# A change to a kernel

A Trainium2 kernel in raw Bass. Each change is traced through the code before it is run; then its result is given, and at the end why.

## The inputs

From the reference program:

~~~python
D_MODEL = 1024
BATCH = 1
SEQ = 128
DEPTH = 1
DEC_BATCH = 1
DEC_SEQ = 1024
PAST_LEN = 128
GRID_W = 64
RWKV_HEADS = 8
RWKV_HEAD_DIM = 64
RWKV_WIDTH = RWKV_HEADS * RWKV_HEAD_DIM
DECAY_LORA = 64
ICLR_LORA = 64
GATE_LORA = 128
N_DIRS = 2
FOURIER_GROUPS = 4
FOURIER_GROUP_DIM = 128
FOURIER_WIDTH = FOURIER_GROUPS * FOURIER_GROUP_DIM
N_BRANCHES = 2
D_FF = 2816
N_MOD = 9
NORM_EPS = 1e-6
GN_EPS = 64e-5
OFF_WD = 3 * RWKV_WIDTH
OFF_AD = OFF_WD + N_DIRS * DECAY_LORA
OFF_GD = OFF_AD + N_DIRS * ICLR_LORA
OFF_F = OFF_GD + GATE_LORA
OFF_GATE = OFF_F + FOURIER_WIDTH
PROJ_W = OFF_GATE + N_BRANCHES * D_MODEL
kernel_name = "hybrid_rwkv7_fnet_macaron_diffusion_step"
_drawn_inputs = setup_inputs
def setup_inputs(seed: int = 0) -> dict:
    key = jax.random.key(seed)
    ks = iter(jax.random.split(key, 40))
    nrm = lambda shape, s: jax.random.normal(next(ks), shape, jnp.float32) * s
    L, D = DEPTH, D_MODEL
    st_shape = (DEC_BATCH, DEPTH, RWKV_HEADS, RWKV_HEAD_DIM, RWKV_HEAD_DIM)
    conv = nrm((L, 3, 3 * RWKV_WIDTH), 0.2)
    conv = conv.at[:, 1].add(1.0)
    return {
        "x_prompt": nrm((BATCH, SEQ, D), 1.0),
        "x_sample": nrm((DEC_BATCH, DEC_SEQ, D), 1.0),
        "state_rwkv_fwd": nrm(st_shape, 0.5),
        "state_rwkv_bwd": nrm(st_shape, 0.5),
        "c": nrm((DEC_BATCH, D), 1.0),
        "c_ctx": nrm((D,), 1.0),
        "ada_w": nrm((L, D, N_MOD * D), 0.5 * D ** -0.5),
        "ada_b": nrm((L, N_MOD * D), 0.01),
        "norm_w": 1.0 + nrm((L, 3, D), 0.02),
        "ffn1_w13": nrm((L, D, 2 * D_FF), D ** -0.5),
        "ffn1_w2": nrm((L, D_FF, D), D_FF ** -0.5),
        "ffn2_w13": nrm((L, D, 2 * D_FF), D ** -0.5),
        "ffn2_w2": nrm((L, D_FF, D), D_FF ** -0.5),
        "w_in": nrm((L, D, PROJ_W), D ** -0.5),
        "gate_b": nrm((L, N_BRANCHES, D), 0.1),
        "conv_rkv": conv,
        "w0": nrm((L, N_DIRS, RWKV_WIDTH), 2.0) - 2.0,
        "w_up": nrm((L, N_DIRS, DECAY_LORA, RWKV_WIDTH), 0.5 * DECAY_LORA ** -0.5),
        "a0": nrm((L, N_DIRS, RWKV_WIDTH), 0.5),
        "a_up": nrm((L, N_DIRS, ICLR_LORA, RWKV_WIDTH), 0.5 * ICLR_LORA ** -0.5),
        "g_up": nrm((L, GATE_LORA, RWKV_WIDTH), GATE_LORA ** -0.5),
        "k_k": 0.85 + nrm((L, RWKV_WIDTH), 0.1),
        "k_a": 1.0 + nrm((L, RWKV_WIDTH), 0.1),
        "r_k": nrm((L, RWKV_HEADS, RWKV_HEAD_DIM), 0.1),
        "lnx_w": 1.0 + nrm((L, RWKV_WIDTH), 0.02),
        "lnx_b": nrm((L, RWKV_WIDTH), 0.02),
        "w_o_rwkv": nrm((L, RWKV_WIDTH, D), RWKV_WIDTH ** -0.5),
        "w_fourier": nrm((L, FOURIER_WIDTH, D), FOURIER_WIDTH ** -0.5),
        "w_out": nrm((L, D, D), D ** -0.5),
        "final_norm": 1.0 + nrm((D,), 0.02),
    }
def setup_inputs(seed=0):
    import zlib
    import numpy as np
    out = dict(_drawn_inputs(seed))
    spreads = {}
    factors = {'state_rwkv_fwd': 8.0,
     'state_rwkv_bwd': 8.0,
     'gate_b': 7.455,
     'lnx_w': 8.0,
     'lnx_b': 8.0,
     'final_norm': 2.932}
    for name, (base, spread) in spreads.items():
        noise = np.random.default_rng([zlib.crc32(name.encode()), seed]).standard_normal(out[name].shape)
        drawn = base * np.exp(spread * noise) if base else spread * noise
        out[name] = __import__('jax').numpy.asarray(drawn.astype(out[name].dtype))
    for name, factor in factors.items():
        out[name] = (out[name] * factor).astype(out[name].dtype)
    return out
~~~

## The kernel

This version passes the check below. Parts that the changes do not touch are left out, as marked.

~~~python
from contextlib import ExitStack, contextmanager
import numpy as np
import concourse.bass as bass
from concourse import mybir
ALU = mybir.AluOpType
ACT = mybir.ActivationFunctionType
F32 = mybir.dt.float32
F32R = mybir.dt.float32r
P = 128
D = 1024
KT = D // P
T_CTX = 128
T_LAT = 1024
T = T_CTX + T_LAT
CH = 384
NC = T // CH
F_TILES = 2816 // P
HEADS, HD = 8, 64
W = HEADS * HD
CT = W // P
CK = 64
# ... lines 22 to 26 left out
GN_EPS = 64e-5
DECAY_SCALE = float(np.exp(-0.5))
J_WD, J_AD, J_GD, J_F, J_GATE = 12, 13, 14, 15, 19
# ... lines 30 to 42 left out
class Kit:
    def __init__(self, nc, ctx, dram):
        self.nc, self.ctx, self.dram = nc, ctx, dram
        self.banks = [ctx.enter_context(nc.psum_tensor(f"bank{b}", [P, 512], F32)) for b in range(8)]
# ... lines 47 to 49 left out
        self.scale = self.resident("scale", [P, 3, KT, 2])
        self.gate = self.resident("gate", [P, 3, KT, 2])
        self.ones = self.resident("ones", [P, P])
        self.eps = self.resident("eps", [P, 2])
# ... lines 54 to 66 left out
    def col(self, name, i=0, n=1):
        a = PACK[name][0]
        return self.vec[:, a + i:a + i + n]
# ... lines 70 to 98 left out
class Roots:
    SQ = 3
    def __init__(self, kit, ctx, tag, prev, banks, n_inv):
        self.kit, self.nc, self.prev, self.banks, self.n_inv = kit, kit.nc, prev, banks, n_inv
        buf = lambda name, shape: ctx.enter_context(kit.nc.sbuf_tensor(f"{name}_{tag}", shape, F32))
# ... lines 104 to 108 left out
    def at(self, buf, k, c):
        return buf[:, k, c * CH:(c + 1) * CH]
# ... lines 111 to 114 left out
    def square(self, eng, owner, c, i):
# ... lines 116 to 121 left out
        out, src = self.sq[:, owner, n % self.SQ], self.at(self.kit.x, k, c)
# ... lines 123 to 136 left out
    def root(self, act, c):
        act.wait_ge(self.stat_done, KT * (c + 1))
        self.nc.scalar.activation(self.inv[:, c % self.n_inv], self.kit.banks[self.banks[c]][:, 0:CH], ACT.Sqrt,
                                  scale=1.0 / D, bias=self.kit.eps[:, 0:1]).then_inc(self.rms_ready, 1)
    def reciprocal(self, dve, c):
        inv = self.inv[:, c % self.n_inv]
        dve.wait_ge(self.rms_ready, c + 1)
        self.nc.vector.reciprocal(inv, inv).then_inc(self.inv_ready, 1)
        dve.wait_ge(self.inv_ready, c + 1)
class Following(Roots):
# ... lines 147 to 150 left out
        buf = lambda name, shape: ctx.enter_context(kit.nc.sbuf_tensor(f"{name}_n{n}", shape, F32))
# ... lines 152 to 154 left out
        self.xn_ready, self.hi_ready = kit.sem(f"xn_ready_n{n}"), kit.sem(f"hi_ready_n{n}")
# ... lines 156 to 160 left out
    def affine(self, c, k, cond):
# ... lines 162 to 165 left out
    def scaled(self, dve, m):
# ... lines 167 to 176 left out
        engine = self.nc.vector if m % 2 or m >= KT else self.nc.gpsimd
# ... lines 178 to 220 left out
    def high(self, act, m):
        c, k = divmod(m, KT)
        act.wait_ge(self.xn_ready, m + 1)
        for cond, a, b in segments(c):
            scale, shift = self.affine(c, k, cond)
            ins = self.nc.scalar.activation(self.at(self.h_hi, k, c)[:, a:b], self.xn[m % DEEP][:, a:b], ACT.Identity,
                                            bias=shift, scale=scale)
        ins.then_inc(self.hi_ready, 1)
        if m % 2 == 0:
            self.full_free(act, m)
            for cond, a, b in segments(c):
                scale, shift = self.affine(c, k, cond)
                ins = self.nc.scalar.activation(self.full[m % DEEP][:, a:b], self.xn[m % DEEP][:, a:b], ACT.Identity,
                                                bias=shift, scale=scale)
# ... lines 235 to 284 left out
class Opening:
# ... lines 286 to 291 left out
    TURN_BANK = (7, 4, 7)
# ... lines 293 to 303 left out
        self.kit, self.n, self.h_hi, self.h_lo = kit, 0, h_hi, h_lo
        buf = lambda name, shape: scratch.enter_context(nc.sbuf_tensor(f"{name}_n0", shape, F32))
# ... lines 306 to 325 left out
    def at(self, buf, k, c):
        return buf[:, k, c * CH:(c + 1) * CH]
    def wait_ready(self, pe, c):
        pe.wait_ge(self.h_ready, KT * (c + 1))
    def third(self, scratch):
        self.raw_third = scratch.enter_context(self.nc.sbuf_tensor("ada_third", [P, 4, 2, D], F32))
        self.cs = scratch.enter_context(self.nc.sbuf_tensor("cond_silu_wide", [P, KT, 32], F32))
# ... lines 333 to 340 left out
        kit = self.kit
# ... lines 342 to 350 left out
    def rows_of(self, pe, i, banks):
        pe.wait_ge(self.ada_loaded[i], 64)
        for half in range(2):
            for kk in range(2):
                for g in range(4):
                    mm = self.nc.tensor.matmul(self.kit.banks[banks[half]][32 * g:32 * g + 32, :], self.cs[:, 2 * g + kk, :],
# ... lines 357 to 359 left out
    def turn(self, pe, i):
        pe.wait_ge(self.S["mod_rows_ready"], i * 2 + 2)
        for mt in range(KT):
            mm = self.nc.tensor.matmul(self.kit.banks[self.TURN_BANK[i]][:, 2 * mt:2 * mt + 2],
# ... lines 364 to 385 left out
    def sum_up(self, pe, i, units, x_added):
        pe.wait_ge(x_added, i * 24)
        for j in units:
            pe.wait_ge(self.S["unit_step"], i * 48 + (16 * j - 80))
            for mt in range(2):
                for cond in range(2):
                    at = self.AT + 4 * j + 2 * mt + cond
                    mm = self.nc.tensor.matmul(self.kit.banks[7][:, at:at + 1], self.acc[:, j % 2, cond, mt * P:(mt + 1) * P],
# ... lines 394 to 396 left out
        for half in range(2):
# ... lines 398 to 400 left out
    def squares(self, owner, eng, c):
        mine = [m for m, (_, _, o) in enumerate(self.order) if o == owner]
        for i, m in enumerate(mine):
# ... lines 404 to 409 left out
            out, src = self.sq[:, owner, i % 2], self.at(self.kit.x, k, c)
# ... lines 411 to 417 left out
    def scalar(self, act, split_weights):
        nc, kit, S = self.nc, self.kit, self.S
# ... lines 420 to 426 left out
        def root(c):
            act.wait_ge(self.stat_done, KT * (c + 1))
            nc.scalar.activation(self.inv[:, c], kit.banks[4 + c][:, 0:CH], ACT.Sqrt, scale=1.0 / D,
                                 bias=kit.eps[:, 0:1]).then_inc(self.rms_ready, 1)
# ... lines 431 to 439 left out
        for m in range(NC * KT):
            c, k = divmod(m, KT)
            act.wait_ge(self.xn_ready, m + 1)
            for cond, a, b in segments(c):
                ins = nc.scalar.activation(self.at(self.h_hi, k, c)[:, a:b], self.xn[m % DEEP][:, a:b], ACT.Identity,
                                           bias=kit.mod[:, 0, k, cond:cond + 1], scale=kit.scale[:, 0, k, cond:cond + 1])
# ... lines 446 to 449 left out
        nc, kit, S = self.nc, self.kit, self.S
# ... lines 451 to 486 left out
        def move(out, src, add=False):
# ... lines 488 to 535 left out
    def add_units(self, dve, i):
# ... lines 537 to 540 left out
        bias = self.kit.vec[:, a:a + 9 * KT].rearrange("p (g x c) -> p g x c", x=6, c=1)[:, group]
# ... lines 542 to 545 left out
        nc, kit = self.nc, self.kit
# ... lines 547 to 552 left out
        kit = self.kit
# ... lines 554 to 568 left out
        nc, kit, S = self.nc, self.kit, self.S
# ... lines 570 to 599 left out
def hidden_stage(kit, tag, tiles, ku, w_up, w_down, norm, moving, combine, gate, prev=None, after=None):
    nc = kit.nc
    kinds = ("a", "b", "d")
    loaded = {q: kit.sem(f"w{q}_loaded_{tag}") for q in kinds}
# ... lines 604 to 615 left out
    part.tiles, part.pairs, part.up_done, part.x_added, part.g_ready, part.w_ready = \
        tiles, pairs, up_done, x_added, g_ready, w_ready
    with ExitStack() as ctx:
        buf = lambda name, shape, dt=F32: ctx.enter_context(nc.sbuf_tensor(f"{name}_{tag}", shape, dt))
# ... lines 620 to 659 left out
        source = {"a": w_up[0], "b": w_up[1], "d": w_down}
# ... lines 661 to 826 left out
        def tensor(pe):
            if norm_part:
                norm_part.tensor(pe)
            def up(i, par, c, early):
# ... lines 831 to 839 left out
                for j in range(2):
                    mm = half_up(par, c, j)
                mm.then_inc(up_done, 1)
            def half_up(par, c, j):
                q, slot, (hi, lo) = "ab"[j], (3 * par + c) % 2, moving[j]
                for k in range(ku):
                    cols, toks = slice(k * P, (k + 1) * P), slice(c * CH, (c + 1) * CH)
                    for m, (w, v) in enumerate(((wlo, hi), (whi, lo), (whi, hi))):
                        mm = nc.tensor.matmul(kit.banks[2 * slot + j][:, 0:CH], w[q][:, par, cols],
# ... lines 849 to 862 left out
            def down(i, c, first=False, stats=None):
# ... lines 864 to 866 left out
                for d in range(KT):
# ... lines 868 to 870 left out
                    for par in range(2):
                        for m, (w, v) in enumerate(((wlo, g_hi), (whi, g_lo), (whi, g_hi))):
                            mm = nc.tensor.matmul(kit.banks[4 + d % 4][:, 0:CH], w["d"][:, par, cols], v[par][:, c],
# ... lines 874 to 921 left out
def ffn(kit, tag, n, w13, w2, prev=None, tile_sums=None):
# ... lines 923 to 939 left out
    def n(self, per, plain, add=0):
# ... lines 941 to 949 left out
def folded_ffn(kit, tag, n, w13, w2, tile_sums, prev):
# ... lines 951 to 961 left out
    loaded = [kit.sem(f"left_loaded{j}_{tag}") for j in range(7)]
    part = Part()
    with ExitStack() as ctx:
        buf = lambda name, shape, dt=F32: ctx.enter_context(nc.sbuf_tensor(f"{name}_{tag}", shape, dt))
# ... lines 966 to 975 left out
    bank = [kit.banks[b][:, 0:C4] for b in range(8)]
# ... lines 977 to 983 left out
    def sync(sp):
        up_a, up_b = kit.dram[w13][0], kit.dram[w13][1]
        def load(u, f):
            low, up = slice(0, D // 2), slice(D // 2, D)
            source = {A11: up_a[f, :, low], A12: up_a[f, :, up], A22: up_b[f, :, up],
# ... lines 989 to 1035 left out
    def affine(eng, owner, t, i):
        k = 2 * i + owner
        eng.wait_ge(s["xn_ready"], t * 2 + k // HALF + 1)
        for cond, a, b in quarter_segments(t):
            scale, shift = kit.scale[:, n, k, cond:cond + 1], kit.mod[:, 3 * n, k, cond:cond + 1]
# ... lines 1041 to 1050 left out
    def reciprocal(dve, t):
        dve.wait_ge(s["rms_ready"], t + 1)
        nc.vector.reciprocal(inv[:, t % 2], inv[:, t % 2]).then_inc(s["inv_ready"], 1)
# ... lines 1054 to 1072 left out
        for half in range(2):
# ... lines 1074 to 1110 left out
        for half in range(2):
# ... lines 1112 to 1157 left out
        def even(t, u, before, sq=None):
# ... lines 1159 to 1175 left out
        def odd(t, u, before, aff=None):
# ... lines 1177 to 1378 left out
        def odd(t, u, before, down=True, made=None):
# ... lines 1380 to 1506 left out
    def tensor(pe):
# ... lines 1508 to 1526 left out
        def products(out, terms, opens):
            for a, (j, r) in enumerate(terms):
                for k in range(HALF):
                    cols = slice(k * P, (k + 1) * P)
                    for m, (w, v) in enumerate(((left_lo, right_hi), (left_hi, right_lo), (left_hi, right_hi))):
                        mm = nc.tensor.matmul(out, w[:, j, cols], v[:, r, k], start=(opens and a == 0 and k == 0 and m == 0),
# ... lines 1533 to 1556 left out
        def down(i, t, d):
# ... lines 1558 to 1563 left out
            for par in range(2):
                for m, (w, v) in enumerate(((wd_lo, g_hi), (wd_hi, g_lo), (wd_hi, g_hi))):
                    mm = nc.tensor.matmul(bank[4 + d % 4], w[:, par, cols], v[:, par, t],
# ... lines 1567 to 1592 left out
        for half in range(2):
# ... lines 1594 to 1601 left out
        for half in range(2):
# ... lines 1603 to 1612 left out
def folded_final(kit, out, prev):
    nc = kit.nc
    scaled, stored = kit.sem("fn_scaled"), kit.sem("fn_stored")
# ... lines 1616 to 1618 left out
    bank = [kit.banks[b][:, 0:C4] for b in range(8)]
# ... lines 1620 to 1643 left out
    def root(act, t):
# ... lines 1645 to 1647 left out
        nc.scalar.activation(inv[:, t % 2], bank[t], ACT.Sqrt, scale=1.0 / D, bias=kit.eps[:, 0:1]).then_inc(rms_ready, 1)
    def reciprocal(dve, t):
        dve.wait_ge(rms_ready, t + 1)
        nc.vector.reciprocal(inv[:, t % 2], inv[:, t % 2]).then_inc(inv_ready, 1)
        dve.wait_ge(inv_ready, t + 1)
    def scale(dve, t, k):
        nc.vector.scalar_tensor_tensor(x_at(k, t), x_at(k, t), kit.col("final_norm", k), inv[:, t % 2],
                                       ALU.mult, ALU.mult).then_inc(scaled, 1)
# ... lines 1656 to 1660 left out
    def sync(sp):
        for t in range(N4):
            for k in range(KT):
                sp.wait_ge(scaled, t * KT + k + 1)
# ... lines 1665 to 1689 left out
class Constants:
    def __init__(self, kit, ctx):
        self.squares = ctx.enter_context(kit.nc.sbuf_tensor("squares", [P, 2, P], F32))
        self.ident, self.pair_ones = self.squares[:, 0], self.squares[:, 1]
        self.one_minus_ka = ctx.enter_context(kit.nc.sbuf_tensor("one_minus_ka", [P, CT], F32))
# ... lines 1695 to 1698 left out
def projection(kit, mix, x_saved, cst, kd_sum, streams, v_back, g_last, prev):
    nc = kit.nc
    saved = kit.sem("x_saved")
    loaded = [kit.sem(f"win_loaded{p}") for p in range(2)]
# ... lines 1703 to 1725 left out
    with ExitStack() as ctx:
        buf = lambda name, shape, dt=F32: ctx.enter_context(nc.sbuf_tensor(name, shape, dt))
# ... lines 1728 to 1736 left out
        row = buf("row_out", [P, 2, T + 4])
# ... lines 1738 to 1743 left out
        bank = kit.banks
        def sync(sp):
            sp.wait_ge(prev.up_done, prev.tiles * 3)
            for p in range(2):
                sp.dma_start(raw[:, p], kit.dram["w_in"][ORDER[p]]).then_inc(loaded[p], 16)
            sp.wait_ge(prev.x_added, prev.pairs * 24)
            for dst, src in ((cst.squares, "squares"), (lora_w, "lora_up")):
                sp.dma_start(dst[:], kit.dram[src]).then_inc(const_loaded, 16)
# ... lines 1752 to 1765 left out
            for p in range(J_END):
                j, par = ORDER[p], p % 2
                if p + 2 < J_END:
                    sp.wait_ge(w_ready, p + 1)
                    sp.dma_start(raw[:, par], kit.dram["w_in"][ORDER[p + 2]]).then_inc(loaded[par], 16)
# ... lines 1771 to 1825 left out
        def scalar(act):
            def high(p, first=False):
                act.wait_ge(loaded[p % 2], (p // 2 + 1) * 16)
# ... lines 1829 to 1835 left out
            def learning(ct, d, c):
# ... lines 1837 to 1840 left out
                for m, (dst, name, ready) in enumerate(((rates[:, d], "w0", "lam_ready"), (learn[:, d], "a0", "a_ready"))):
                    act.wait_ge(S["lora_done"], 2 * n + m + 1)
                    src, bias = bank[6 + m], kit.col(name, d * CT + ct)
                    if d == 0:
                        ins = nc.scalar.activation(dst[:, part(c)], src[:, 0:CH], ACT.Sigmoid, bias=bias)
                    elif c == 0:
                        nc.scalar.activation(dst[:, T_CTX - 1::-1], src[:, 0:T_CTX], ACT.Sigmoid, bias=bias)
                        ins = nc.scalar.activation(dst[:, T - 1:T - 1 - (CH - T_CTX):-1], src[:, T_CTX:CH], ACT.Sigmoid,
                                                   bias=bias)
# ... lines 1850 to 1853 left out
            def kept(ct, d):
                act.wait_ge(S["a_ready"], 6 * ct + (3 if d else 6))
                nc.scalar.activation(keep[:, d], learn[:, d], ACT.Identity, scale=kit.col("k_a", ct),
                                     bias=cst.one_minus_ka[:, ct:ct + 1]).then_inc(S["tka_ready"], 1)
            def powers(ct, d):
# ... lines 1859 to 1865 left out
                nc.scalar.activation(rates[:, d], rates[:, d], ACT.Exp, scale=DECAY_SCALE).then_inc(S["ig_ready"], 1)
            def square(kc):
# ... lines 1868 to 1870 left out
                nc.scalar.activation(sq, kk[:, kc % 2], ACT.Square).then_inc(S["kk_squared"], 1)
            def root(kc, c):
                act.wait_ge(S["kk_summed"], kc * NC + c + 1)
                nc.scalar.activation(sq[:, part(c)], bank[6 + c % 2][:, 0:CH], ACT.Sqrt).then_inc(S["kk_rooted"], 1)
            for p in range(J_END):
# ... lines 1876 to 1881 left out
                for c in range(NC):
# ... lines 1883 to 1886 left out
                    src = bank[3 * par + c]
# ... lines 1888 to 1902 left out
                    else:
                        ins = nc.scalar.activation(row[:, par, part(c)], src[:, 0:CH], ACT.Sigmoid,
                                                   bias=kit.col("gate_b", j - J_GATE))
# ... lines 1906 to 1942 left out
        def vector(dve):
# ... lines 1944 to 1966 left out
            def scale(kc):
# ... lines 1968 to 1970 left out
            def divide(kc, chunks=range(NC)):
                for c in chunks:
# ... lines 1973 to 1976 left out
                    nc.vector.reciprocal(v, v).then_inc(S["kk_inverted"], 1)
# ... lines 1978 to 2009 left out
            def fold(p):
# ... lines 2011 to 2017 left out
                tt(apart, halves[:, :, 1:8, 0], halves[:, :, 15:8:-1, 0], ALU.subtract).then_inc(S["fold_step"], 1)
                tt(together, halves[:, :, 1:8, 0], halves[:, :, 15:8:-1, 0], ALU.add).then_inc(S["fold_step"], 1)
                tt(left[:, 0, 1:32], left[:, 0, 1:32], right[:, 0, 31:0:-1], ALU.subtract).then_inc(S["fold_step"], 1)
# ... lines 2021 to 2088 left out
        def tensor(pe):
# ... lines 2090 to 2110 left out
            def product(p, c):
# ... lines 2112 to 2118 left out
                for k in range(KT):
                    cols, toks = slice(k * P, (k + 1) * P), part(c)
                    for m, (wt, v) in enumerate(((wlo, h_hi), (whi, h_lo), (whi, h_hi))):
                        mm = nc.tensor.matmul(bank[3 * par + c][:, 0:CH], wt[:, par, cols], v[:, k, toks],
                                              start=(k == 0 and m == 0), stop=(k == KT - 1 and m == 2))
                mm.then_inc(proj_done, 1)
# ... lines 2125 to 2155 left out
MASK_W = 192
def scans(kit, cst, streams, v_rows, n_blocks, x_blocks, o, g_last, states_in, states_out, prev):
    nc = kit.nc
    NU = 2 * NTT
    AR, BKV, NKR = 6, 5, 5
# ... lines 2161 to 2165 left out
    ar_loaded = [kit.sem(f"sc_ar_loaded{p}") for p in range(AR)]
    bkv_loaded = [kit.sem(f"sc_bkv_loaded{p}") for p in range(BKV)]
# ... lines 2168 to 2174 left out
    with ExitStack() as ctx:
        buf = lambda name, shape, dt=F32: ctx.enter_context(nc.sbuf_tensor("sc_" + name, shape, dt))
# ... lines 2177 to 2183 left out
        bk, masks = buf("bk", [P, BKV, CT, 4, CK]), buf("masks", [P, MASK_W])
# ... lines 2185 to 2188 left out
        ar, vs, z = buf("ar", [P, AR, 2, CT, P]), buf("vs", [P, BKV, CT, P]), buf("z", [P, 2, 2, CT, HD])
        bank = kit.banks
        live = lambda k: 0 <= k < NU
        half = lambda e: slice(64 * e, 64 * e + 64)
# ... lines 2193 to 2216 left out
        def load_ar(sp, k):
            for q in range(2):
                sp.dma_start(*ar_of(k, q)).then_inc(ar_loaded[k % AR], 16)
        def load_bkv(sp, k):
# ... lines 2221 to 2225 left out
            for dst, src in pieces + [(both, key)] + [(vs[:, k % BKV, :, half(1 - c)], v[:, :, half(c)]) for c in range(2)]:
                sp.dma_start(dst, src).then_inc(bkv_loaded[k % BKV], 16)
        def load_unit(sp, k):
            if live(k):
                if k >= AR:
                    sp.wait_ge(S["z_done"], 2 * (k - AR) + 2)
                load_ar(sp, k)
                if k >= BKV:
                    sp.wait_ge(S["full7"], f7(k - BKV, "kb1"))
# ... lines 2235 to 2268 left out
        def gpsimd(pool):
# ... lines 2270 to 2280 left out
            def grown(m, c):
# ... lines 2282 to 2285 left out
                nc.gpsimd.tensor_tensor(zg[:, c], z_of(m),
                                        g_last[:, m % 2, :, 2 * (m // 2) + c:2 * (m // 2) + c + 1]
                                        .broadcast_to([P, CT, HD]), ALU.mult).then_inc(S["zg_ready"], 1)
# ... lines 2289 to 2310 left out
        def scalar(act):
# ... lines 2312 to 2326 left out
            def level(k, w):
# ... lines 2328 to 2331 left out
                for at in range(0, P, 2 * side):
                    c, to = at // CK, at % CK + side
# ... lines 2334 to 2340 left out
            def values(n):
                act.wait_ge(S["full7"], f7(n, "v"))
                for c in range(2):
                    ins = copy(uv[half(1 - c), n % 2, :, :, c],
                               bank[7][half(1 - c)].rearrange("p (c e i) -> p c e i", c=CT, e=2))
# ... lines 2346 to 2349 left out
            for m in slots:
# ... lines 2351 to 2382 left out
                if live(n):
                    from6(n, "x64", x_wide[:].rearrange("p h t -> p (h t)"))
                    turned_keys(n, 1)
                    for c in range(2):
                        act.wait_ge(S["wa_done"], 2 * n + c + 1)
                        copy(wa[:, c], bank[4 + c][:, 0:CT * CK].rearrange("p (c t) -> p c t", c=CT))\
# ... lines 2389 to 2391 left out
        def vector(dve):
# ... lines 2393 to 2397 left out
            def plus_one(n, q):
                dve.wait_ge(S["full6"], f6(n, q))
                tt(q_plus[:], eights(bank[6][:]), masks[:, M_EYE].rearrange("p (h t) -> p h t", h=1)
                   .broadcast_to([P, HEADS, CK]), ALU.add).then_inc(S["free6"], 1)
            def corrected(m, c):
                dve.wait_ge(S["u_done"], 2 * m + c + 1)
                nc.vector.tensor_copy(uv[half(c), m % 2, :, 1, c], bank[1][half(c), 0:CT * HD].rearrange("p (c i) -> p c i", c=CT))\
                    .then_inc(S["u_dve"], 1)
            def masked(k, r, e):
                dve.wait_ge(S["am_done"], 2 * k + r + 1)
                tt(nkr[:, k % NKR, e, 2 * r:2 * r + 2].rearrange("p x c m t -> p (x c) (m t)"),
                   bank[4 + e][:].rearrange("p (x f) -> p x f", x=4),
                   masks[:, M_WITHIN].rearrange("p (x f) -> p x f", x=1).broadcast_to([P, 4, 2 * CK]),
                   ALU.mult).then_inc(S["am_ready"], 1)
            def state(m, c):
# ... lines 2413 to 2415 left out
                for ct in range(CT):
                    ins = nc.vector.scalar_tensor_tensor(z_of(m)[:, ct], bank[2][:, ct * HD:(ct + 1) * HD],
# ... lines 2418 to 2504 left out
        def tensor(pe):
            mm = nc.tensor.matmul
            heads = [(ct, e, e * CT + ct) for ct in range(CT) for e in range(2)]
            pe.wait_ge(prev.evicted, J_END * NC - 3)
            def within(k, r):
                if r == 0:
                    pe.wait_ge(ar_loaded[k % AR], 32 * (k // AR + 1))
                    pe.wait_ge(bkv_loaded[k % BKV], 80 * (k // BKV + 1))
# ... lines 2513 to 2516 left out
                for c2 in range(2):
                    ct = 2 * r + c2
                    for c in range(2):
                        for e in range(2):
                            at = c2 * 256 + c * 128
                            ins = mm(bank[4 + e][:, at:at + 2 * CK].rearrange("p (m t) -> p m t", m=2),
                                     bk[half(e), k % BKV, ct, 2 * c:2 * c + 2].rearrange("p q t -> p (q t)"),
                                     ar[half(e), k % AR, :, ct, half(c)], start=True, stop=True)
                ins.then_inc(S["am_done"], 1)
            def fill6(n, q):
                pe.wait_ge(S["free6"], f6(n, q) - 1)
            def fill7(n, q):
                pe.wait_ge(S["free7"], f7(n, q) - 1)
            def product(out, left, right, h, source, target):
                return mm(eights(out[:])[half(target), h], left[half(source), h], right[half(source), h],
                          start=True, stop=True)
            def turn_values(n):
                if n:
                    fill7(n, "v")
                else:
                    pe.wait_ge(prev.evicted, J_END * NC)
                    pe.wait_ge(prev.lam_ready, 6 * CT)
                    pe.wait_ge(prev.a_ready, 6 * CT)
                    pe.wait_ge(prev.kk_rooted, NC * CT)
                for ct in range(CT):
                    ins = nc.tensor.transpose(bank[7][:, ct * P:(ct + 1) * P], vs[:, n % BKV, ct], cst.ident)
                ins.then_inc(S["full7"], 1)
            def turn_keys(n, c):
                fill7(n, f"kb{c}")
                for ct in range(CT):
                    ins = nc.tensor.transpose(bank[7][:, ct * P:(ct + 1) * P],
                                              bk[:, n % BKV, ct, 2 * c:2 * c + 2].rearrange("p q t -> p (q t)"), cst.ident)
                ins.then_inc(S["full7"], 1)
            def turn_a(n):
                pe.wait_ge(S["am_ready"], 4 * min(n + 4, NU))
                if n:
                    pe.wait_ge(S["wa_out"], 2 * n)
                for ct in range(CT):
                    ins = nc.tensor.transpose(bank[4][:, ct * P:(ct + 1) * P], ar[:, n % AR, 0, ct], cst.ident)
                ins.then_inc(S["a_done"], 1)
            def correct(m, c):
                if m < 2 and c == 0:
                    pe.wait_ge(S["states_in"], 32)
                    pe.wait_ge(S["preset"], 7)
                if m >= 2 or c:
                    pe.wait_ge(S["z_ready"], 2 * m + (1 if c else -2))
                pe.wait_ge(S["wa_out"], 2 * m + 2)
                pe.wait_ge(S["wy_done"], m + 1)
                for ct, e, h in heads:
                    ins = mm(bank[e][half(c), ct * HD:(ct + 1) * HD], wa[half(e), c, ct], z_of(m)[half(e), ct],
                             start=False, stop=True, skip_group_check=True)
                ins.then_inc(S["u_done"], 1)
            def read_out(m, c, ct, e):
                if ct == 0 and e == 0 and c == 0 and m:
                    pe.wait_ge(S["o_ready"], m)
                at = ct * P + CK * c
                mm(bank[3][half(e), at:at + CK], z_of(m)[half(e), ct], ar[half(e), m % AR, 1, ct, half(c)],
                   start=(c == 0 and ct == 0), stop=False, skip_group_check=True)
            def write(m, c):
# ... lines 2576 to 2579 left out
                for ct, e, h in heads:
                    ins = mm(bank[2][half(e), ct * HD:(ct + 1) * HD], kb[:, m % 2, ct, c, half(e)], uv[:, m % 2, ct, e, c],
                             start=(ct == 0), stop=True, skip_group_check=True)
                ins.then_inc(S["z_done"], 1)
            def outputs(m, c):
                for ct, e, h in heads:
                    at = ct * P + CK * c
                    ins = mm(bank[3][half(e), at:at + CK], uv[:, m % 2, ct, e, c], nkr[:, m % NKR, e, ct, c, 1],
# ... lines 2588 to 2599 left out
            def next_to(n, w, right, h, turned):
                for c in range(2):
                    ins = product(bank[6], n45[:, n % 2, w], right, h, c, 1 - c if turned else c)
                return ins
            def before_chunk(n, h, ct, e):
                for c in range(2):
                    ins = mm(bank[7][half(c), h * HD:(h + 1) * HD], nkr[half(1 - c), n % NKR, e, ct, c, 0],
                             uv[half(1 - c), n % 2, ct, e, c], start=True, stop=True)
                return ins
            for m in slots:
# ... lines 2610 to 2653 left out
                if live(n):
# ... lines 2655 to 2663 left out
                    for ct, e, h in heads:
                        for c in range(2):
                            ins = mm(bank[4 + c][half(e), ct * CK:(ct + 1) * CK], a_tall[half(c), ct, e],
                                     x_wide[half(c), h], start=True, stop=True)
# ... lines 2668 to 2671 left out
                if live(n):
                    if n:
                        pe.wait_ge(S["u_act"], 2 * n)
                        pe.wait_ge(S["u_dve"], 2 * n)
                    for ct, e, h in heads:
                        for c in range(2):
                            ins = mm(bank[e][half(c), ct * HD:(ct + 1) * HD], x_wide[half(c), h], y[half(c), h],
                                     start=(ct == 0), stop=False, skip_group_check=True)
                    ins.then_inc(S["wy_done"], 1)
    part = Part()
    part.engines(sync, scalar, vector, gpsimd, tensor)
    return part
def head_norm(kit, cst, mix, o, kd_sum, o_hi, o_lo, waves):
    nc = kit.nc
    s = {q: kit.sem("hn_" + q) for q in (
        "loaded", "mean_done", "centered", "rk_ones", "rk_ready", "squared", "var_done", "rooted", "inverted", "scaled",
        "affine", "bonus_done", "bonus_v", "with_bonus", "gate_done", "gated", "hi_ready", "lo_ready",
        "f_in", "dft_in", "g_done", "g_ready")}
    r_loaded, v_loaded = ([kit.sem(f"hn_{q}_loaded{ct}") for ct in range(CT)] for q in "rv")
    r_first = [kit.sem(f"hn_r_first{c}") for c in range(NC)]
    with ExitStack() as ctx:
        buf = lambda name, shape, dt=F32: ctx.enter_context(nc.sbuf_tensor(name, shape, dt))
        r, v = buf("hn_r", [P, CT, T]), buf("hn_v", [P, CT, T])
        gd, g_up = buf("hn_gd", [P, T]), buf("hn_g_up", [P, W])
        rk_ones = buf("hn_rk_ones", [P, CT, P])
        f, cs = buf("fo_f", [P, FG, T]), buf("fo_cs", [P, 2 * FD])
        one_root = buf("hn_one_root", [P, 1])
        steps = CT * NC
        ct_of, part = (lambda m: m // NC), (lambda m: slice(m % NC * CH, m % NC * CH + CH))
        at = lambda a, m: a[:, ct_of(m), part(m)]
        bank = lambda m, q: kit.banks[4 * (m % 2) + q][:, 0:CH]
        waves_bank = lambda u: kit.banks[4 * (u % 2) + 3]
        def skewed(stages):
            for t in range(steps + max(lag for lag, _ in stages)):
                for lag, piece in stages:
                    if 0 <= t - lag < steps:
                        piece(t - lag)
        def sync(sp):
            for ct in range(CT):
# ... lines 2711 to 2715 left out
                sp.dma_start(v[:, ct], mix[2 * CT + ct]).then_inc(v_loaded[ct], 16)
                if ct == 0:
                    sp.dma_start(g_up[:], kit.dram["g_up"]).then_inc(s["loaded"], 16)
                    sp.dma_start(gd[:], mix[J_GD]).then_inc(s["loaded"], 16)
                if ct == 1:
                    sp.dma_start(cs[:], kit.dram["dft_features"]).then_inc(s["f_in"], 16)
                    sp.dma_start(f[:], mix[J_F:J_GATE].rearrange("c p t -> p c t")).then_inc(s["f_in"], 16)
            sp.dma_start(waves.dft_ctx[:], kit.dram["dft_context"]).then_inc(s["dft_in"], 16)
            sp.dma_start(waves.dft[:], kit.dram["dft_latents"]).then_inc(s["dft_in"], 16)
        def tensor(pe):
            def sums(m):
                if m >= 2:
                    pe.wait_ge(s["rooted"], m - 1)
                nc.tensor.matmul(bank(m, 0), cst.pair_ones, at(o, m), start=True, stop=True).then_inc(s["mean_done"], 1)
            def variance(m):
                pe.wait_ge(s["squared"], m + 1)
                nc.tensor.matmul(bank(m, 0), cst.pair_ones, at(r, m), start=True, stop=True).then_inc(s["var_done"], 1)
            def bonus(m):
                pe.wait_ge(s["rk_ones"], ct_of(m) + 1)
                pe.wait_ge(s["rk_ready"], m + 1)
                if m >= 2:
                    pe.wait_ge(s["bonus_v"], m - 1)
                nc.tensor.matmul(bank(m, 1), rk_ones[:, ct_of(m)], at(kd_sum, m), start=True, stop=True)\
                    .then_inc(s["bonus_done"], 1)
            def gate(m):
                if m >= 2:
                    pe.wait_ge(s["gated"], m - 1)
                elif m == 0:
                    pe.wait_ge(s["loaded"], 32)
                nc.tensor.matmul(bank(m, 2), g_up[:, ct_of(m) * P:(ct_of(m) + 1) * P], gd[:, part(m)],
                                 start=True, stop=True).then_inc(s["gate_done"], 1)
# ... lines 2747 to 2763 left out
                        ins = nc.tensor.matmul(out[:, q * FD:(q + 1) * FD],
                                               f[:, q, T_CTX + 512 * (1 - odd):][:, i * P:(i + 1) * P],
                                               cs[:, odd * FD:(odd + 1) * FD], start=True, stop=True)
                ins.then_inc(s["g_done"], 1)
            skewed([(0, sums), (1, bonus), (1, variance), (2, gate), (3, channels)])
        def scalar(act):
            def square(m):
                act.wait_ge(s["centered"], m + 1)
                act.wait_ge(s["rk_ready"], m + 1)
                nc.scalar.activation(at(r, m), at(o, m), ACT.Square).then_inc(s["squared"], 1)
            def root(m):
                act.wait_ge(s["var_done"], m + 1)
                nc.scalar.activation(at(r, m), bank(m, 0), ACT.Sqrt, scale=1.0 / HD, bias=kit.eps[:, 1:2])\
                    .then_inc(s["rooted"], 1)
            def affine(m):
                act.wait_ge(s["scaled"], m + 1)
                nc.scalar.activation(at(r, m), at(o, m), ACT.Identity, scale=kit.col("lnx_w", ct_of(m)),
                                     bias=kit.col("lnx_b", ct_of(m))).then_inc(s["affine"], 1)
            def high(m):
                act.wait_ge(s["gated"], m + 1)
                nc.scalar.activation(at(o_hi, m), at(o, m), ACT.Copy).then_inc(s["hi_ready"], 1)
            def channels(u):
                if u >= 11:
                    return
                act.wait_ge(s["g_done"], u + 1)
                src = waves_bank(u)
                if u < 2:
                    for q in range(2):
                        ins = nc.scalar.activation(waves.g_ctx[:, :, 2 * u + q], src[:, q * 2 * FD:(q + 1) * 2 * FD]
                                                   .rearrange("p (a t) -> p a t", a=2), ACT.Copy)
                elif u == 2:
                    ins = nc.scalar.activation(waves.g_left[0:2, :], src[0:2, :], ACT.Copy)
                else:
                    ins = nc.scalar.activation(waves.g[:, u - 3], src[:], ACT.Copy)
                ins.then_inc(s["g_ready"], 1)
            nc.scalar.activation(one_root[:], kit.eps[:, 0:1], ACT.Sqrt)
            skewed([(0, square), (1, root), (2, affine), (3, channels), (3, high)])
        def vector(dve):
            def center(m):
                dve.wait_ge(s["mean_done"], m + 1)
                nc.vector.scalar_tensor_tensor(at(o, m), bank(m, 0), -1.0 / HD, at(o, m), ALU.mult, ALU.add)\
                    .then_inc(s["centered"], 1)
            def normed(m):
                dve.wait_ge(s["rooted"], m + 1)
                nc.vector.reciprocal(at(kd_sum, m), at(r, m)).then_inc(s["inverted"], 1)
                dve.wait_ge(s["inverted"], m + 1)
                nc.vector.tensor_tensor(at(o, m), at(o, m), at(kd_sum, m), ALU.mult).then_inc(s["scaled"], 1)
            def bonus(m):
                dve.wait_ge(s["bonus_done"], m + 1)
                dve.wait_ge(v_loaded[ct_of(m)], 16)
                nc.vector.tensor_tensor(at(v, m), bank(m, 1), at(v, m), ALU.mult).then_inc(s["bonus_v"], 1)
            def gated(m):
                dve.wait_ge(s["with_bonus"], m + 1)
                dve.wait_ge(s["gate_done"], m + 1)
                nc.vector.tensor_tensor(at(o, m), bank(m, 2), at(v, m), ALU.mult).then_inc(s["gated"], 1)
            skewed([(0, center), (2, bonus), (3, gated), (1, normed)])
        def gpsimd(pool):
            def weighted(m):
                pool.wait_ge(r_loaded[ct_of(m)] if ct_of(m) else r_first[m], 16)
                nc.gpsimd.tensor_tensor(at(kd_sum, m), at(r, m), at(kd_sum, m), ALU.mult).then_inc(s["rk_ready"], 1)
                if m % NC == 0:
                    nc.gpsimd.tensor_scalar(rk_ones[:, ct_of(m)], cst.pair_ones, kit.col("r_k", ct_of(m)), None, ALU.mult)\
                        .then_inc(s["rk_ones"], 1)
            def with_bonus(m):
                pool.wait_ge(s["affine"], m + 1)
                pool.wait_ge(s["bonus_v"], m + 1)
                nc.gpsimd.tensor_tensor(at(v, m), at(v, m), at(r, m), ALU.add).then_inc(s["with_bonus"], 1)
            def low(m):
                pool.wait_ge(s["hi_ready"], m + 1)
                nc.gpsimd.tensor_tensor(at(o_lo, m), at(o, m), at(o_hi, m).bitcast(F32), ALU.subtract)\
                    .then_inc(s["lo_ready"], 1)
            skewed([(0, weighted), (2, with_bonus), (3, low)])
# ... lines 2836 to 2842 left out
        buf = lambda name, shape: before.enter_context(nc.sbuf_tensor(name, shape, F32))
# ... lines 2844 to 2851 left out
def fourier(kit, waves, f_hi, f_lo, x_saved, prev):
# ... lines 2853 to 2856 left out
    with ExitStack() as ctx:
        buf = lambda name, shape, dt=F32: ctx.enter_context(nc.sbuf_tensor(name, shape, dt))
# ... lines 2859 to 2864 left out
        bank = kit.banks
# ... lines 2866 to 2868 left out
        def sync(sp):
            sp.wait_ge(prev.s["lo_ready"], prev.steps)
            for k in range(KT):
                sp.dma_start(kit.x[:, k], x_saved[k]).then_inc(s["x_in"], 16)
        def tensor(pe):
# ... lines 2874 to 2880 left out
            for q in (0, 3, 1, 2):
                extra, ch = bank[4 + q][:, 0:512:256], slice(q * FD, (q + 1) * FD)
                if q < 3:
                    pe.wait_ge(prev.s[("rooted", "bonus_v", "gated")[q]], prev.steps)
# ... lines 2885 to 2906 left out
        def scalar(act):
            copy = lambda out, src: nc.scalar.activation(out, src, ACT.Copy)
            act.wait_ge(prev.s["dft_in"], 32)
            act.wait_ge(prev.s["g_ready"], 11)
            act.wait_ge(prev.s["with_bonus"], prev.steps)
            act.wait_ge(prev.s["gated"], prev.steps)
# ... lines 2913 to 2934 left out
        def vector(dve):
            tt = nc.vector.tensor_tensor
            for n, i in enumerate(ORDER):
                dve.wait_ge(s["hi"], 2 * n + 2)
                tt(dft_lo[:, cols(i)], dft[:, cols(i)], dft_hi[:, cols(i)].bitcast(F32), ALU.subtract)\
                    .then_inc(s["lo"], 1)
                tt(g_lo[:, i], g[:, i], g_hi[:, i].bitcast(F32), ALU.subtract).then_inc(s["lo"], 1)
                if n == 4:
                    dve.wait_ge(s["left_hi"], 1)
                    tt(left_lo[0:2, :], g_left[0:2, :], left_hi[0:2, :].bitcast(F32), ALU.subtract).then_inc(s["left_lo"], 1)
            for q in range(FG):
# ... lines 2946 to 2955 left out
                tt(out[:, 15:0:-1, 31:0:-1], even[:, 1:16, 1:32], sine[:, 1:16, 1:32], ALU.subtract).then_inc(s["whole"], 1)
                tt(out[:, 0, 31:0:-1], even[:, 0, 1:32], sine[:, 0, 1:32], ALU.subtract).then_inc(s["whole"], 1)
                tt(out[:, 1:8, 0:33:32].rearrange("p r c -> p c r"), pairs(even)[:, :, 1:8, 0], pairs(sine)[:, :, 1:8, 0],
                   ALU.add)
                tt(out[:, 15:8:-1, 0:33:32].rearrange("p r c -> p c r"), pairs(even)[:, :, 1:8, 0],
                   pairs(sine)[:, :, 1:8, 0], ALU.subtract).then_inc(s["whole"], 1)
                nc.vector.tensor_copy(out[:, 0:9:8, 32], even[:, 0:9:8, 0]).then_inc(s["whole"], 1)
                nc.vector.tensor_copy(out[:, 0:9:8, 0], sine[:, 0:9:8, 0]).then_inc(s["whole"], 1)
                if q == 0:
                    dve.wait_ge(s["ctx_hi"], 1)
                    tt(f_lo[:, :, 0:T_CTX], by_group(ctx_out[:]), f_hi[:, :, 0:T_CTX].bitcast(F32), ALU.subtract)\
                        .then_inc(s["ctx_lo"], 1)
                dve.wait_ge(s["out_hi"], q + 1)
                tt(f_lo[:, q, T_CTX:T], whole[:, q % 2], f_hi[:, q, T_CTX:T].bitcast(F32), ALU.subtract)\
# ... lines 2970 to 2974 left out
    part.s, part.before = s, prev.s
    return part
class Merge:
    on_pool = True
    def __init__(self, kit, mix):
        self.kit, self.nc, self.mix = kit, kit.nc, mix
        self.left, self.right = kit.sem("gated_a"), kit.sem("gated_b")
        self.loaded = [kit.sem(f"gates_loaded{p}") for p in range(2)]
# ... lines 2983 to 2985 left out
    def load(self, sp, f, slot, first, g32_ready):
        if not first:
            self.kit.hold(sp, g32_ready, f * 3 - 3)
        for b in range(2):
            sp.dma_start(self.gates[:, slot, b], self.mix[f + (J_GATE + KT * b)]).then_inc(self.loaded[slot], 16)
    def scalar(self, act, a, out):
        return self.nc.scalar.activation(out, a, ACT.Copy)
    def vector(self, dve, pair, par, n, c, b, act_out, g32, g32_ready):
        if c == 0:
            dve.wait_ge(self.loaded[par], (pair + 1) * 32)
# ... lines 2996 to 2999 left out
    def pool(self, pool, pair, par, n, c, act_out, g32, g32_ready):
        if c == 0:
            pool.wait_ge(self.loaded[par], (pair + 1) * 32)
# ... lines 3003 to 3012 left out
def final_norm(kit, out, prev):
    nc = kit.nc
    scaled, stored = kit.sem("fn_scaled"), kit.sem("fn_stored")
    with ExitStack() as ctx:
        y = ctx.enter_context(nc.sbuf_tensor("fn_y", [P, KT, T], F32))
        norm = Roots(kit, ctx, "final", prev, (0, 1, 2), NC)
        at = norm.at
        def scale(dve, m):
            c, k = divmod(m, KT)
            nc.vector.scalar_tensor_tensor(at(y, k, c), at(kit.x, k, c), kit.col("final_norm", k), norm.inv[:, c],
                                           ALU.mult, ALU.mult).then_inc(scaled, 1)
# ... lines 3024 to 3034 left out
        def sync(sp):
            for m in range(NC * KT):
                c, k = divmod(m, KT)
                sp.wait_ge(scaled, m + 1)
# ... lines 3039 to 3060 left out
def program(nc, dram, y_out, states_out):
# ... lines 3062 to 3067 left out
    with ExitStack() as ctx:
        kit = Kit(nc, ctx, dram)
        mixer = ExitStack()
        with ExitStack() as decays:
            with kit.stage():
                first = ffn(kit, "ffn1", 0, "ffn1_w13", "ffn1_w2", tile_sums=tile_sums)
                cst = Constants(kit, mixer)
                o, kd_sum = kit.x[:, 0:CT], kit.x[:, CT:KT]
# ... lines 3076 to 3123 left out
    tiles = lambda m: m.reshape(4, P, -1).transpose(1, 0, 2).reshape(P, -1)
# ... lines 3125 to 3173 left out
~~~

## The check

Each version is built for the chip and then run in the instruction-level simulator with its race detector on. The run must end, and the outputs must be finite and agree with the reference within bounds. A version can fail by a data race, a semaphore race, a deadlock, NaN or inf, wrong values, a read of memory that it has not written, or a refusal by the build. The simulator fills memory that was never written with NaN and refuses most reads of bytes that still belong to an earlier tile.

## Change 1, to the kernel above

~~~diff
--- before.py
+++ after.py
@@ -2530,6 +2530,11 @@
             def product(out, left, right, h, source, target):
                 return mm(eights(out[:])[half(target), h], left[half(source), h], right[half(source), h],
                           start=True, stop=True)
+            def turned(out, at, src):
+                for source, target in ((0, 0), (1, 1), (0, 1), (1, 0)):
+                    ins = mm(out[half(target), at + CK * source:at + CK * (source + 1)], src[half(source), half(target)],
+                             cst.ident[half(source), half(source)], start=True, stop=True)
+                return ins
             def turn_values(n):
                 if n:
                     fill7(n, "v")
@@ -2539,20 +2544,19 @@
                     pe.wait_ge(prev.a_ready, 6 * CT)
                     pe.wait_ge(prev.kk_rooted, NC * CT)
                 for ct in range(CT):
-                    ins = nc.tensor.transpose(bank[7][:, ct * P:(ct + 1) * P], vs[:, n % BKV, ct], cst.ident)
+                    ins = turned(bank[7], ct * P, vs[:, n % BKV, ct])
                 ins.then_inc(S["full7"], 1)
             def turn_keys(n, c):
                 fill7(n, f"kb{c}")
                 for ct in range(CT):
-                    ins = nc.tensor.transpose(bank[7][:, ct * P:(ct + 1) * P],
-                                              bk[:, n % BKV, ct, 2 * c:2 * c + 2].rearrange("p q t -> p (q t)"), cst.ident)
+                    ins = turned(bank[7], ct * P, bk[:, n % BKV, ct, 2 * c:2 * c + 2].rearrange("p q t -> p (q t)"))
                 ins.then_inc(S["full7"], 1)
             def turn_a(n):
                 pe.wait_ge(S["am_ready"], 4 * min(n + 4, NU))
                 if n:
                     pe.wait_ge(S["wa_out"], 2 * n)
                 for ct in range(CT):
-                    ins = nc.tensor.transpose(bank[4][:, ct * P:(ct + 1) * P], ar[:, n % AR, 0, ct], cst.ident)
+                    ins = turned(bank[4], ct * P, ar[:, n % AR, 0, ct])
                 ins.then_inc(S["a_done"], 1)
             def correct(m, c):
                 if m < 2 and c == 0:
~~~

### Trace

1. The diff, in order.
 - A new helper `turned(out, at, src)` issues four `mm` calls with `start=True, stop=True`. Their pairs (source, target) are (0,0), (1,1), (0,1), (1,0), and each contracts 64 partitions and writes 64 partitions by 64 columns.
 - `turn_values` calls it on `bank[7]` at `ct * P` with `vs[:, n % BKV, ct]`. The increment of `full7` stays on the last `ins`.
 - `turn_keys` calls it on `bank[7]` with two q-slices of `bk`, and still increments `full7`.
 - `turn_a` calls it on `bank[4]` with `ar[:, n % AR, 0, ct]`, and still increments `a_done`.
 - All waits stay.

2. Is the arithmetic a transpose? The stationary operand is `src[half(source), half(target)]`, K=64 and M=64; the moving operand is `cst.ident[half(source), half(source)]`, a 64x64 identity. The product has row j and column i equal to src[64s+i, 64t+j], and goes to `out[half(target), at + CK * source:...]`, with CK=64. For (0,1), rows 0-63 and columns 64-127 of src land at partitions 64-127 and columns at..at+63. That matches a full transpose, and all four quarters are covered once. The values are right.

3. Are the operands legal? Both inputs start at partition 0 or 64, the same for stationary and moving. The output starts at partition 0 or 64. For ct=3 the columns end at 384+128=512, the bank's edge. `src` is a [128, 128] view in each call: for `bk`, two q by CK=64 gives 128 columns. `ident` is part of `squares`, which the old transposes also read whole. This gives no ground for a refusal.

4. Do the accumulation flags spoil data? Each call has `start=True`, which clears has_written bits over the bank and the written quadrants, never data. No later quarter accumulates onto another. Bank 7 and bank 4 hold whole transposes guarded by `fill7` and by `am_ready` and `wa_out`, so no open group in them is seen here.

5. Does the single increment still cover all four quarters? The last matmul for ct=3 is (1,0). The Trainium skill's TensorE page says concurrent matmuls complete in program order, so `full7` and `a_done` mean that all sixteen have landed. Readers on the scalar engine are therefore still ordered behind the bank's filling.

6. What orders the sixteen writes against one another? The old transpose used all 128 rows of the array. Now source 0 uses row tile 0 and source 1 uses the row tile starting at 64. Trace `turn_values(0)`, ct=0:
 - (0,0): row tile 0, bank 7, partitions 0-63, columns 0-63.
 - (1,1): row tile 64, bank 7, partitions 64-127, columns 64-127. The quadrants are disjoint from the previous ones.
 - (0,1): row tile 0, bank 7, partitions 64-127, columns 0-63. These are the quadrants that (1,1) is writing, from the other row tile.
 - (1,0): row tile 64, bank 7, partitions 0-63. These are the quadrants of (0,0).
 Then ct=1 starts with (0,0) on partitions 0-63 from row tile 0, right behind (1,0) from row tile 64. No wait stands between any of them.

7. Is that pairing safe because the queue is in order? The PSUM page of the Trainium skill states that two TensorE writes from different row tiles of one tiling mode into one bank and quadrant collide, even on other columns, and that software must synchronize them. Matmuls in different row groups run concurrently, starting about 4 ns apart, while 64 columns take longer. Completion order does not separate their writes.

8. Does the printed kernel elsewhere write like this? `within` sends row tile e to `bank[4 + e]`. `next_to` puts sources c=0 and c=1 in different halves of bank 6. `before_chunk` does the same in bank 7. In `x_wide`/`y` into `bank[e][half(c)]` the row tile is c, and `correct` then writes the same halves with row tile e, but only after `pe.wait_ge(S["wy_done"], m + 1)`, a wait of the tensor engine on its own matmuls. The conflict is thus kept apart there, and `turned` has no counterpart.

9. Other places: `turn_keys` repeats the pattern on bank 7 for each c, and `turn_a` on bank 4. No semaphore count changes, so `f7` and `a_done` thresholds still hold and no deadlock arises. `vs`, `bk` and `ar` are read over the same bytes as before.

10. Weighing: values, counts, legality and coverage close. The unordered pair (1,1) then (0,1) in one bank and quadrants occurs on the first call, for every ct and every unit, and is met before any output could be compared. The forecast is a PSUM bank conflict, reported as a data race. The remaining doubt is whether the detector treats two row tiles of one engine as unordered.

Verdict before the run: it fails with a data race (chance of passing: 13 in 100).

### Result

The version failed with a data race.

~~~text
PsumBankConflict: PSUM bank conflict (core 0): PE WRITE(bank7) and the earlier PE WRITE(bank7) both use PSUM bank 7, partitions 64-95, and nothing orders them: the earlier instruction is PE instruction #7598 and engine PE is only synchronized with PE instructions through #7588. PSUM collision: two Tensor Engine matmuls from different row tiles (stationary operands at SBUF partitions 64 and 0, tiling mode 64x64) write the same PSUM bank quadrant (partitions 64-127 and 64-127) without ordering. The PE array runs different row tiles of one tiling mode concurrently; on trn2 this is NRT error 1004 (PSUM_COLLISION) at 4 or more fp32 columns per matmul and silently wrong sums at 1-2 columns.
Prior Instruction I-11178 :  PE Matmult out=[dt.float32@bank7_set+32832:[[512, 64], [1, 64]]] in=[dt.float32@squares_set+16448:[[256, 64], [1, 64]], dt.float32@sc_vs_set+163904:[[2560, 64], [1, 64]]] start_tensor_calc=True stop_tensor_calc=True tile_size=(64, 64) tile_position=(64, 64) 
Current Instruction I-11179 :  PE Matmult out=[dt.float32@bank7_set+32768:[[512, 64], [1, 64]]] in=[dt.float32@squares_set:[[256, 64], [1, 64]], dt.float32@sc_vs_set+64:[[2560, 64], [1, 64]]] start_tensor_calc=True stop_tensor_calc=True tile_size=(64, 64) tile_position=(0, 64) 
~~~

## Trying a fix

Steps 6 and 7 found this. I-11178, PE #7598, is pair (1,1) with `sc_vs` at partition 64; I-11179 is (0,1) at partition 0. Both write bank 7, partitions 64-127. Contracting all 128 partitions keeps two column tiles without row tiles, for all three callers.

~~~diff
--- before.py
+++ after.py
@@ -2532,7 +2532,6 @@
                           start=True, stop=True)
             def turned(out, at, src):
-                for source, target in ((0, 0), (1, 1), (0, 1), (1, 0)):
-                    ins = mm(out[half(target), at + CK * source:at + CK * (source + 1)], src[half(source), half(target)],
-                             cst.ident[half(source), half(source)], start=True, stop=True)
+                for target in range(2):
+                    ins = mm(out[half(target), at:at + P], src[:, half(target)], cst.ident, start=True, stop=True)
                 return ins
             def turn_values(n):
~~~

Each call now uses the full row span. Its two outputs lie in separate partition halves, and calls for successive `ct` share one row tile, so no unordered row-tile pair remains. `write` already pairs a 128-partition contraction with `half(e)` outputs in bank 2. Against the identity the product is still the transpose, ending at column 512. Counts and space are unchanged. The remaining risk is a later fault, hidden by the early stop, in bank 4 or 7. Chance of passing: 93 in 100.

The patched version passed the check.

The pass confirms that no unordered row-tile pair is left in any of the three callers; the patched version was not run on a chip. The patch cures the fault: `turned` still writes by column tile, through matmuls against `cst.ident`, with no added wait. It gives up the split by source half. That split could be kept with a wait of the tensor engine that covers its earlier matmuls, such as `correct` has on `wy_done`, or with an explicit drain, or a separate bank for each source half.

## Why change 1 failed

The deciding rule is on the Trainium skill's PSUM page: different row tiles may not write one bank and quadrant at the same time, and software must keep them apart. Queue order is not enough. Before the change each `nc.tensor.transpose` contracted all 128 partitions, so these lines had no separate row tiles.

A chip would be harmed too: the message gives error 1004 at 4 or more fp32 columns per matmul, and these have 64. The PSUM page records the same measurement. This kernel on a chip is not run.

The trace in hindsight. The forecast was right, and by the right cause. Step 6 decided it with the pair (1, 1) and (0, 1), and step 7 supplied the rule. Recounted: 4 calls for each of 4 ct make sixteen matmuls, and ct=3 ends at column 512. The result settles step 10's doubt: the detector does treat two row tiles of one engine as unordered. The repeats in `turn_keys` and `turn_a` named in step 9 follow from the code but were not reached by the failing run; the patched version has none of them, because all three callers share the mended helper and its eight matmuls per call of a caller.

To carry over. When a full 128-row transpose or matmul is split into pieces of fewer rows, list for each piece its row tile, tiling mode, bank and output quadrants, and look for two row tiles of one tiling mode that write the same bank and a shared quadrant with no semaphore wait for the earlier matmul and no explicit drain between them. A split by target half alone makes column tiles, which write separate quadrants.
